# A change to a kernel

A Trainium2 kernel in raw Bass. Each change is traced through the code before it is run; then its result is given, and at the end why.

## The inputs

From the reference program:

~~~python
D_MODEL = 1024
BATCH = 1
SEQ = 512
DEPTH = 2
DEC_BATCH = 8
DEC_SEQ = 8
PAST_LEN = 256
PAGE_SIZE = 128
N_A = DEPTH // 2
N_B = DEPTH - N_A
CONV_W = 31
N_HEADS = 16
N_KV = 4
GROUP = N_HEADS // N_KV
HEAD_DIM = D_MODEL // N_HEADS
KV_W = N_KV * HEAD_DIM
Q_W = N_HEADS * HEAD_DIM
L_CMP = 32
STRIDE = 16
CMP_R = L_CMP // STRIDE
CMP_HID = 2 * HEAD_DIM
L_SEL = 64
TOP_N = 16
WINDOW = 512
Q_BLK = 128
D_FF = (8 * D_MODEL + 3 * 256 - 1) // (3 * 256) * 256
N_MOD = 6 * DEPTH + 4
EPS = 1e-6
FORCE = 1e3
NEG = -1e30
kernel_name = 'yoco_conformer_nsa_decoder_step'
~~~

The reference program's inputs, by name, type and shape:

~~~text
x_prompt: float32 [1, 512, 1024]
x_sample: float32 [8, 8, 1024]
cache_kv: float32 [20, 128, 4, 4, 64]
page_table: int32 [8, 2]
state_win: float32 [8, 256, 2, 4, 64]
state_conv: float32 [1, 8, 30, 1024]
c_prompt: float32 [1, 1024]
c_sample: float32 [8, 1024]
w_ada: float32 [1024, 16384]
b_ada: float32 [16384]
norm_g: float32 [2, 2, 1024]
conv_w_pw1: float32 [1, 1024, 2048]
conv_b_pw1: float32 [1, 2048]
conv_w_dw: float32 [1, 31, 1024]
conv_b_dw: float32 [1, 1024]
conv_ln_g: float32 [1, 1024]
conv_ln_b: float32 [1, 1024]
conv_w_pw2: float32 [1, 1024, 1024]
ffn_w_up: float32 [2, 1024, 5632]
ffn_w_down: float32 [2, 2816, 1024]
kv_norm_g: float32 [1024]
w_kv: float32 [1024, 1536]
w_cmp1: float32 [2, 32, 64, 128]
w_cmp2: float32 [2, 128, 64]
pe_cmp: float32 [2, 32, 64]
nsa_w_in: float32 [1, 1024, 1072]
nsa_w_o: float32 [1, 1024, 1024]
final_norm_g: float32 [1024]
~~~

## The kernel

This version passes the check below. Parts that the changes do not touch are left out, as marked.

~~~python
from contextlib import ExitStack
import concourse.bass as bass
from concourse import mybir
F32 = mybir.dt.float32
F32R = mybir.dt.float32r
I32 = mybir.dt.int32
ACT = mybir.ActivationFunctionType
ALU = mybir.AluOpType
AX = mybir.AxisListType
P = 128
D = 1024
DC = D // P
TP = 512
NB, NT = 8, 8
TS = NB * NT
T = TP + TS
HT = T // 2
CW = 31
# ... lines 19 to 24 left out
PAST = 256
NCS = (PAST + NT - LC) // ST + 1
PG = 128
NPG = PAST // PG
EPS = 1e-6
SCALE = HD ** -0.5
NKS = PAST + TS
# ... lines 32 to 37 left out
UNITS = []
# ... lines 39 to 51 left out
U_FFN = [len(UNITS), 0]
# ... lines 53 to 55 left out
U_IN = len(UNITS)
UNITS += [("in", 0, DC, _m * P, P) for _m in range(DC)] + [("in", 0, DC, D, 3 * NH)]
U_WO = len(UNITS)
UNITS += [("wo", 0, DC, _m * P, P) for _m in range(DC)]
U_FFN[1] = len(UNITS)
UNITS += _ffn_units(1)
NU = len(UNITS)
F_UNITS = 2 * FHC + DC
STEPS = (CW + 3) // 4
RING = 3
LOOP_PAIRS = 3
LOOPS = FHC // LOOP_PAIRS
assert 2 * LOOP_PAIRS % RING == 0
STRIP = 512
N_STRIP = 16 * D // STRIP
# ... lines 71 to 78 stand in the diff
PROMPTS = [(0, 1), (0, 3), (1, 3), (1, 1), (2, 1), (0, 2), (2, 3), (0, 0),
           (3, 3), (1, 0), (1, 2), (2, 0), (2, 2), (3, 1), (3, 2), (3, 0)]
SMP_FRONT = [2, 6, 7, 9, 10, 11, 12, 13]
SMP_BACK = [3, 8, 8, 10, 12, 12, 14, 15]
def KVI(n):
    return PROMPTS[n]
def _blocks(n):
    i = KVI(n)[1]
    return [(2, 0)] + [(br, kb) for br in range(2) for kb in range(i + 1)]
def _back(n):
    steps = len(_blocks(n))
    out = [("turn", n, 0)]
    for x_ in range(1, steps):
        out += [("turn", n, x_), ("prod", n, x_ - 1)]
    return out + [("prod", n, steps - 1)]
def _attention_plan():
# ... lines 95 to 100 left out
    for j in range(len(PROMPTS) + 1):
# ... lines 102 to 116 left out
        while n_old < len(old) or n_smp < len(smp):
# ... lines 118 to 143 left out
def build(nc, a, o, c):
    ctx = ExitStack()
    with ctx:
        sems = {}
        def S(name):
            if name not in sems:
                sems[name] = ctx.enter_context(nc.semaphore(name))
            return sems[name]
# ... lines 152 to 169 left out
        sqb = at("sqb", [P, DC, T], rH)
# ... lines 171 to 175 left out
        u_p = at("u_p", [P, DC, CW - 1 + TP], rF)
        u_s = at("u_s", [P, DC, CW - 1 + NT, NB], rF + DC * (CW - 1 + TP) * 4)
        y = at("y", [P, DC, T], rF + (DC * (CW - 1 + TP) + DC * NB * (CW - 1 + NT)) * 4)
        assert DC * (CW - 1 + TP) + DC * NB * (CW - 1 + NT) + DC * T <= 2 * FHC * T
        us4 = at("us4", [P, 4, (CW - 1 + NT) * NB], rF + (DC * (CW - 1 + TP) + DC * NB * (CW - 1 + NT) + DC * T) * 4)
        assert (DC * (CW - 1 + TP) + DC * NB * (CW - 1 + NT) + DC * T + 4 * NB * (CW - 1 + NT)) <= 2 * FHC * T
        rows0 = at("rows0", [P, 5, P], rF + DC * (CW - 1 + TP) * 4 + DC * NB * (CW - 1 + NT) * 4)
# ... lines 183 to 203 left out
        rA = region(RING_ADA * 4 * STRIP * 4)
        ada = at("ada", [P, RING_ADA, 4, STRIP], rA)
# ... lines 206 to 220 left out
        assert o3 + 1312 <= rA + RING_ADA * 4 * STRIP * 4
# ... lines 222 to 242 left out
        qs = at("qs", [P, 2, NB, G, NT], rS)
# ... lines 244 to 251 left out
        wdT = place("wdT", [P, CW * DC])
# ... lines 253 to 265 left out
        tmask = place("tmask", [P, NT])
# ... lines 267 to 283 left out
        def row_of(s_):
            return ada_rows[s_ >= STRIPS_FIRST + 2]
# ... lines 286 to 291 left out
        tile_done, tile_free = S("tile_done"), S("tile_free")
        ada_in = [S(f"ada_in{i}") for i in range(3)]
        ada_used, ada_row, ada_tr, ada_ev = S("ada_used"), S("ada_row"), S("ada_tr"), S("ada_ev")
# ... lines 295 to 300 left out
        def load_unit(sp, u, shift=0):
# ... lines 302 to 304 left out
            sp.dma_start(raw[:, slot, 0:K, 0:w], src[:, :, bass.ds(c0 + shift, w)]).then_inc(raw_in[slot], 16)
        def load_ada(sp, n):
            if n >= RING_ADA:
                sp.wait_ge(ada_used, n - RING_ADA + 1)
            c0, k0 = n // 2 * STRIP, n % 2 * 4
            sp.dma_start(ada[:, n % RING_ADA], wada[:, k0:k0 + 4, c0:c0 + STRIP]).then_inc(ada_in[n % RING_ADA], 16)
# ... lines 311 to 316 left out
        win_rows = a["state_win"].rearrange("b (q e) t h d -> b q e (t h d)", e=2)
# ... lines 318 to 320 left out
        wss = o["win_sample"].rearrange("b s t h d -> b s (t h d)")
        CMP_PLAN = {0: [], 1: [], 2: [("bias", 0), ("turn", 0), ("turn", 1)], 3: [("turn", 2), ("turn", 3)],
                    4: [("hidden", 0)], 5: [("keys", 0)], 6: [("turn", 4), ("turn", 5)], 7: [("turn", 6), ("turn", 7)],
                    8: [("hidden", 1)], 9: [("keys", 1)], 10: [("pairs", 0)], 11: [("prompt", 0), ("prompt_out", 0)]}
        RT_PLAN = {0: [], 1: [0], 2: [1, 2], 3: [3, 4], 4: [5, 6], 5: [7, 8], 6: [9, 10, 11], 7: [12, 13, 14]}
        def turned(eng, m):
            j = TURN[m]
            eng.wait_ge(S("pt_act") if j % 2 else S("pt_dve"), j // 2 + 1)
        def smp_done(eng):
            for par in range(2):
                mine = [b for b in range(NB) if TURN[("s_oturn", b, 0)] % 2 == par]
                if mine:
                    turned(eng, ("s_oturn", mine[-1], 0))
        block = ctx.enter_context(nc.Block())
        @block.sync
# ... lines 336 to 343 stand in the diff
                load_unit(sp, u)
            while n_ada < 2 * (STRIPS_FIRST + 2) + RING_ADA:
                load_ada(sp, n_ada)
                n_ada += 1
            u_next = RING
            for u in range(U_PW2):
                sp.wait_ge(lo_ready, u_next - RING + 1)
                load_unit(sp, u_next)
                u_next += 1
                for _k in range(2 * STRIP_PLAN[u]):
                    if n_ada < 2 * N_STRIP:
                        load_ada(sp, n_ada)
                        n_ada += 1
            while n_ada < 2 * N_STRIP:
                load_ada(sp, n_ada)
                n_ada += 1
            def plain(to):
                nonlocal u_next
                while u_next < to:
                    sp.wait_ge(lo_ready, u_next - RING + 1)
                    load_unit(sp, u_next)
                    u_next += 1
            for layer in range(2):
                if layer:
                    plain(U_WO)
                    for b in range(NB):
                        if b < 2:
                            sp.wait_ge(tile_done, U_WO)
                        elif b == 2:
                            sp.wait_ge(S("gs_dve"), 2)
                            sp.wait_ge(S("pt_pe"), TURN[("p_gates", 0, 0)] + 1)
                        else:
                            sp.wait_ge(S("s_pv"), b - 2)
                        for pg in range(NPG):
                            page = sp.value_load(pgt[0:1, b * NPG + pg:b * NPG + pg + 1], min_val=0,
                                                 max_val=a["cache_kv"].shape[0] - 1)
                            n = PG // 2
                            sp.dma_start(Cs[b % 3][pg * n:(pg + 1) * n],
                                         page_rows[bass.ds(page, 1), :, :, 512:1024].rearrange("n q e f -> (n q) e f"))\
                                .then_inc(S(f"s_in{b % 3}"), 16)
                        sp.dma_start(Cw[b % 3][:], win_rows[b]).then_inc(S(f"s_in{b % 3}"), 16)
                    sp.wait_ge(S("s_pv"), NB)
                    plain(U_WO + RING)
                for hf in range(2):
                    u0 = U_FFN[layer] + hf * F_UNITS
                    plain(u0)
                    n = 2 * LOOP_PAIRS
                    with sp.Fori(0, LOOPS) as i:
                        for k in range(n):
                            sp.wait_ge(lo_ready, i * n + (u0 + k - RING + 1))
                            load_unit(sp, u0 + k, shift=i * (LOOP_PAIRS * P))
# ... lines 395 to 398 left out
        def _(pool):
            def load_rows(bk):
# ... lines 401 to 406 left out
                else:
                    src = a["state_conv"].rearrange("l b t d -> (l b t) d")[120 * (bk - 5):120 * (bk - 4), :]
# ... lines 409 to 412 left out
            nc.gpsimd.memset(epst[:], EPS).then_inc(S("const"), 1)
            nc.gpsimd.memset(cpad[:], 0.0).then_inc(S("const"), 1)
            nc.gpsimd.memset(u_p[:, :, 0:CW - 1], 0.0).then_inc(S("const"), 1)
            for bk in range(5, 7):
                load_rows(bk)
            pool.dma_start(pgt[:], a["page_table"].rearrange("b n -> (b n)").unsqueeze(0)).then_inc(S("pg_in"), 16)
            nc.gpsimd.memset(wd4[:], 0.0).then_inc(S("wd4"), 1)
            pool.wait_ge(S("xi_pe"), 7)
            pool.wait_ge(S("wd4"), 1)
            nc.gpsimd.memset(us4[96:P, :, (CW - 4 + NT) * NB:], 0.0).then_inc(S("wd4"), 1)
            pool.wait_ge(S("wd4"), 2)
            pool.wait_ge(S("vec_dve"), 4 + 16)
            for j in range(DC):
                if j >= 2:
# ... lines 427 to 437 stand in the diff
            pool.dma_start(distc[:], c["distc"]).then_inc(S("cb_in"), 16)
            pool.dma_start(maskc[:], c["maskc"]).then_inc(S("cb_in"), 16)
            pool.dma_start(tmask[:], c["tmask"]).then_inc(S("cb_in"), 16)
            pool.dma_start(tabc[:], c["tabc"]).then_inc(S("cb_in"), 16)
            for h in range(NH):
                if h:
                    pool.wait_ge(S("slopes"), 2 * h)
                nc.gpsimd.memset(qsc[64 * (h % 2):64 * (h % 2) + 64, h // 2:h // 2 + 1], -SCALE / SLOPES[h]).then_inc(S("slopes"), 1)
                pool.wait_ge(S("slopes"), 2 * h + 1)
                nc.gpsimd.memset(slk[:, h:h + 1], SLOPES[h]).then_inc(S("slopes"), 1)
            w1 = a["w_cmp1"].rearrange("t (j l) d e -> t (l d) j e", l=2)
            pool.dma_start(w1k[:], w1[0]).then_inc(S("w1_in"), 16)
# ... lines 450 to 455 stand in the diff
                    page = pool.value_load(pgt[0:1, b * NPG + pg:b * NPG + pg + 1], min_val=0,
                                           max_val=a["cache_kv"].shape[0] - 1)
                    n = PG // 2
                    for e in range(2):
                        src = page_rows[bass.ds(page, 1), :, e, 0:512]
                        pool.dma_start(Cb[b % 2][pg * n:(pg + 1) * n, :, e, :],
                                       src.rearrange("n q (h d) -> (n q) h d", d=HD)).then_inc(S(f"cc_in{b % 2}"), 16)
            pool.wait_ge(S("st_ck"), sums_done(2))
            pool.dma_start(dist[:], c["dist"]).then_inc(S("dist_in"), 16)
            pool.wait_ge(S("hp_pe"), 3)
            pool.wait_ge(tile_free, U_KV + 10)
            for par in range(2):
                pool.dma_start(Ksw[64 * par:64 * par + 64], kvT[64 - 64 * par:128 - 64 * par, 0:4, 0:TP]).then_inc(S("ksw_in"), 16)
            for tb in range(5):
# ... lines 470 to 474 left out
                else:
                    pool.dma_start(kvs, stage[0:TS, 0, :]).then_inc(S("kv_out0"), 16)
                    pool.wait_ge(S("rt_ev"), 5 * tb + 5)
                    for b in range(NB):
                        pool.dma_start(wss[b, PAST:PAST + NT, :], winst[NT * b:NT * b + NT, 0, :]).then_inc(S("win_out"), 16)
            pool.wait_ge(tile_done, U_WO)
# ... lines 481 to 489 left out
                    for s in (0, 2, 4, 6, 1, 3, 5, 7):
                        nc.gpsimd.tensor_tensor(Pp[:, n % 2, s, 0:L], Pp[:, n % 2, s, 0:L],
                                                wgt[:, n % 2, s:s + 1].to_broadcast([P, L]), ALU.mult).then_inc(S("scaled"), 1)
                elif what == "s_weigh":
                    pool.wait_ge(S("s_wgt"), n + 1)
                    for br in range(2):
                        nc.gpsimd.tensor_tensor(Ps[:, n % 2, br, :], Ps[:, n % 2, br, :],
                                                wgtS[:, n % 2, 1 + br:2 + br].to_broadcast([P, NKS]),
                                                ALU.mult).then_inc(S("s_scaled"), 1)
            for tb in range(5):
                n = P if tb < 4 else TS
                pool.wait_ge(S("fe_act"), tb + 1)
                pool.wait_ge(S("fe_dve"), tb + 1)
                dst = o["y_prompt"][0, tb * P:(tb + 1) * P, :] if tb < 4 else o["y_sample"].rearrange("b t d -> (b t) d")
# ... lines 504 to 510 stand in the diff
            def split_hi(u, ub=None):
                if u >= NU:
                    return
                K, w = UNITS[u][2], UNITS[u][4]
                if ub is None:
                    act.wait_ge(raw_in[u % RING], 16 * (u // RING + 1))
                    if u >= RING:
                        act.wait_ge(tile_done, u - RING + 1)
                else:
                    i, n = ub
                    act.wait_ge(raw_in[u % RING], i * (16 * n // RING) + 16 * (u // RING + 1))
                    act.wait_ge(tile_done, i * n + (u - RING + 1))
                A(wh[:, u % RING, 0:K, 0:w], raw[:, u % RING, 0:K, 0:w], ACT.Copy).then_inc(hi_ready, 1)
            def strip_out(s_, turned):
                if s_ is not None:
                    act.wait_ge(ada_used, 2 * s_ + 2)
                    if s_:
                        act.wait_ge(ada_tr, s_)
                    A(row_of(s_)[:], ps[:, 6, :], ACT.Copy).then_inc(ada_row, 1)
                if turned is not None:
                    act.wait_ge(ada_tr, turned + 1)
                    for k in range(4):
                        q = 4 * turned + k
                        A(mods[:, q, :], ps[:, 7, 16 * k:16 * k + 9], ACT.Identity, bias=badaT[:, q:q + 1]).then_inc(ada_ev, 1)
# ... lines 535 to 544 left out
            def norm_hi(k):
                sh = NORMS[k][1]
                if k == 3:
                    act.wait_ge(tile_done, U_IN)
                if k < 5:
                    act.wait_ge(S("n_s"), 3 * k + 3)
                    A(Hh[:, :, TP:T], fs[:], ACT.Copy).then_inc(S("n_hi"), 1)
                for cc in range(DC):
                    act.wait_ge(S("n_t"), DC * k + cc + 1)
                    dst = Hh if k < 5 else xf
                    A(dst[:, cc, 0:TP], t2[:, cc % 2, 0:TP], ACT.Identity,
                      bias=mods[:, sh * DC + cc, 0:1]).then_inc(S("n_hi"), 1)
            act.dma_start(rows0[0:8, 4, :], a["c_prompt"].rearrange("b (k p) -> (b k) p", p=P)).then_inc(S("c_in"), 16)
            act.dma_start(rows0[8:72, 4, :], a["c_sample"].rearrange("b (k p) -> (b k) p", p=P)).then_inc(S("c_in"), 16)
            vrows = rows0[0:R_END, 0, :]
            at_row = 0
            for name, n in (("norm_g", 32), ("conv_b_pw1", 16), ("conv_b_dw", 8), ("conv_ln_g", 8),
                            ("conv_ln_b", 8), ("kv_norm_g", 8), ("final_norm_g", 8), ("pe_cmp", 32)):
                flat = a[name]
                dims = "abcd"[:len(flat.shape)]
                if len(dims) > 1:
# ... lines 566 to 575 stand in the diff
            act.wait_ge(S("const"), 4)
            A(cpad[:, :, 0:1 + NB], ps[:, 6, 0:72].rearrange("p (b k) -> p k b", k=DC), ACT.Copy).then_inc(S("vec_act"), 1)
            def block_out(bk):
                act.wait_ge(S("xi_pe"), bk + 1)
                n = xi_rows[bk]
                src = ps[:, 2 * ROW_BANK[bk] + 1, 0:4 * n].rearrange("p (c t) -> p c t", c=4)
                if bk < 5:
                    dst = x[:, 4:8, bk * P:bk * P + n]
                else:
                    dst = u_s[:, 4:8, 0:CW - 1, 4 * (bk - 5):4 * (bk - 4)].rearrange("p c t b -> p c b t")
                    src = src.rearrange("p c (b t) -> p c b t", b=4)
                A(dst, src, ACT.Copy).then_inc(S("xi_act"), 1)
            def square0(c0, c1):
                for cc in range(c0, c1):
                    A(sqb[:, cc, :], x[:, cc, :], ACT.Square).then_inc(S("st_sq"), 1)
# ... lines 591 to 595 left out
            strip_out(0, None)
            block_out(5)
            act.wait_ge(S("vec_dve"), 3)
            strip_out(1, 0)
# ... lines 600 to 603 left out
            strip_out(2, 1)
            strip_out(3, 2)
            strip_out(None, STRIPS_FIRST - 1)
            norm_hi(0)
            strip_out(STRIPS_FIRST, None)
            def sample_rows(j):
# ... lines 610 to 614 left out
                for g in range(4):
                    for sh in range(4):
                        n = (CW - 1 + NT - sh) * NB
                        A(us4[32 * sh:32 * sh + 32, g, 0:n], u_s[32 * g:32 * g + 32, j, sh:, :].rearrange("p t b -> p (t b)"),
                          ACT.Copy).then_inc(S("us4_in"), 1)
            def sample_out(j):
                act.wait_ge(S("cs_pe"), j + 1)
                A(y[:, j, TP:T].rearrange("p (b t) -> p t b", b=NB), ps[:, 7, TS:2 * TS].rearrange("p (t b) -> p t b", b=NB),
                  ACT.Identity, bias=vT[:, R_BDW + j:R_BDW + j + 1]).then_inc(S("cs_ev"), 1)
            s_ = STRIPS_FIRST + 1
            for j in range(DC):
                for k in range(2):
                    u = 2 * j + k
                    if u == 1 or STRIP_PLAN[u] > 1:
                        strip_out(s_, s_ - 1)
                        s_ += 1
                    if k == 1:
                        act.wait_ge(tile_done, u + 1)
                        if j >= 2:
                            act.wait_ge(tile_free, 2 * (j - 1))
                        else:
                            act.wait_ge(S("n_lo"), 9)
                        A(halves(t2[:, j % 2, :]), tile(u), ACT.Sigmoid,
                          bias=vT[:, R_B1 + DC + j:R_B1 + DC + j + 1]).then_inc(S("sig"), 1)
                    split_hi(u + SPLIT_AHEAD)
                    if u in CONV_AT:
                        sample_out(CONV_AT[u])
                    if STRIP_PLAN[u]:
                        strip_out(s_, s_ - 1)
# ... lines 644 to 655 stand in the diff
            A(stage[0:TS, 1, :].rearrange("p (b f) -> p b f", b=2), ps[0:TS, 2:4, :], ACT.Copy).then_inc(S("cr_ev"), 1)
            act.wait_ge(S("cr_ev"), 2)
            act.dma_start(o["conv_prompt"][0, 0], stage[0:CW - 1, 0, :]).then_inc(S("cr_out"), 16)
            for t in range(NT):
                act.dma_start(o["conv_sample"][0, :, CW - 1 - NT + t, :], stage[NB * t:NB * t + NB, 1, :]).then_inc(S("cr_out"), 16)
            act.wait_ge(S("ln_pe"), DC)
            A(halves(mu[:]), stats0, ACT.Copy, scale=1.0 / D).then_inc(S("ln_mu"), 1)
            for cc in range(DC):
                act.wait_ge(S("ln_yc"), cc + 1)
# ... lines 665 to 684 stand in the diff
            def ffn(layer):
                act.wait_ge(S("n_lo"), 9 * (2 if layer == 0 else 5))
                for hf in range(2):
                    u0 = U_FFN[layer] + hf * F_UNITS
                    q0 = (2 * layer + hf) * FHC
                    for p in range(FHC):
                        ua, q = u0 + 2 * p, q0 + p
                        t = t2[:, q % 2, :]
                        act.wait_ge(tile_done, ua + 1)
                        split_hi(ua + SPLIT_AHEAD)
                        if q >= 2:
                            act.wait_ge(S("ff_lo"), q - 1)
                        A(halves(t), tile(ua), ACT.Silu).then_inc(S("ff_silu"), 1)
                        split_hi(ua + 1 + SPLIT_AHEAD)
                        act.wait_ge(tile_free, ua + 2)
# ... lines 700 to 744 left out
            def rows_out(k):
# ... lines 746 to 751 left out
                if g3 == 0 and tb == 0:
                    act.wait_ge(S("cr_out"), 16 * (1 + NT))
# ... lines 754 to 759 left out
            for t in range(DC):
# ... lines 761 to 763 left out
                act.wait_ge(tile_done, u + 1)
# ... lines 765 to 778 left out
            def evacuate(m):
# ... lines 780 to 804 left out
                elif what == "s_oturn":
                    q = src[0:HD, 0:P].rearrange("p (c r t) -> p c r t", c=DC, r=2)
                    A(oTs[0:HD, :, NT * n:NT * n + NT], q[:, :, 0], ACT.Copy).then_inc(S("o_smp"), 1)
                    A(oTs[HD:P, :, NT * n:NT * n + NT], q[:, :, 1], ACT.Copy).then_inc(S("pt_act"), 1)
# ... lines 809 to 854 left out
        def _(dve):
# ... lines 856 to 863 left out
            def norm(k):
# ... lines 865 to 870 left out
                dve.wait_ge(ada_ev, 2 * max(4 * (sh + 1), 4 * (sc + 1)))
                V.scalar_tensor_tensor(acoef[:], mods[:, sc * DC:(sc + 1) * DC, :], 1.0,
                                       vT[:, g0:g0 + DC].unsqueeze(2).to_broadcast([P, DC, 1 + NB]),
                                       ALU.add, ALU.mult).then_inc(S("n_a"), 1)
# ... lines 875 to 879 left out
                def per_seq(ap):
                    return ap.unsqueeze(3).to_broadcast([P, DC, NB, NT])
# ... lines 882 to 889 left out
                V.tensor_tensor(f4, f4, per_seq(mods[:, sh * DC:(sh + 1) * DC, 1:]), ALU.add).then_inc(S("n_s"), 1)
# ... lines 891 to 895 left out
                def low(cc):
                    dve.wait_ge(S("n_hi"), 9 * k + cc + 2)
                    V.scalar_tensor_tensor(Hl[:, cc, 0:TP], t2[:, cc % 2, 0:TP], mods[:, sh * DC + cc, 0:1],
                                           Hh[:, cc, 0:TP].bitcast(F32), ALU.add, ALU.subtract).then_inc(S("n_lo"), 1)
# ... lines 900 to 909 left out
            def add_square(st, m):
# ... lines 911 to 915 left out
                V.tensor_tensor(mu[:], t2[:, 0, :] if m == 1 else mu[:], t2[:, m % 2, :], ALU.add).then_inc(S("st_add"), 1)
            def residual(rs, m, u):
                g = GATES[rs] * DC + m
                t = tile(u)
                dve.wait_ge(tile_done, u + 1)
                dve.wait_ge(x_upd, DC * rs + max(m - 1, 0))
                V.tensor_tensor(rtmp[:, m % 2, :].rearrange("p (b t) -> p b t", b=NB),
                                t[:, 1, HT - TS:HT].rearrange("p (b t) -> p b t", b=NB),
                                mods[:, g, 1:].unsqueeze(2).to_broadcast([P, NB, NT]), ALU.mult).then_inc(S("r_s"), 1)
                V.scalar_tensor_tensor(x[:, m, 0:HT], t[:, 0, :], mods[:, g, 0:1], x[:, m, 0:HT],
                                       ALU.mult, ALU.add).then_inc(S("r_p"), 1)
                V.scalar_tensor_tensor(x[:, m, HT:TP], t[:, 1, 0:TP - HT], mods[:, g, 0:1], x[:, m, HT:TP],
                                       ALU.mult, ALU.add).then_inc(tile_free, 1)
                dve.wait_ge(S("r_s"), DC * rs + m + 1)
                V.tensor_tensor(x[:, m, TP:T], x[:, m, TP:T], rtmp[:, m % 2, :], ALU.add).then_inc(x_upd, 1)
            for bk in range(7):
                if bk == 5:
                    dve.wait_ge(S("st_sq"), 1)
                    for cc in range(1, DC):
# ... lines 935 to 937 left out
                        V.tensor_tensor(sqb[:, 0, :], sqb[:, 0, :], sqb[:, cc, :], ALU.add).then_inc(S("st_a0"), 1)
# ... lines 939 to 942 left out
                    V.tensor_reduce(sel32[:], ident[:].rearrange("p (g c) -> p c g", c=32), AX.X, ALU.add).then_inc(S("vec_dve"), 1)
# ... lines 944 to 946 left out
                    for g in range(4):
                        for sh in range(4):
                            V.tensor_copy(wd4[32 * sh:32 * sh + 32, g, 0:(CW - sh + 3) // 4, :],
                                          wd_k[32 * g:32 * g + 32, sh:CW:4, :]).then_inc(S("vec_dve"), 1)
# ... lines 951 to 958 left out
                else:
                    dst = u_s[:, 0:4, 0:CW - 1, 4 * (bk - 5):4 * (bk - 4)].rearrange("p c t b -> p c b t")
# ... lines 961 to 969 left out
            for j in range(DC):
# ... lines 971 to 974 left out
                n0 = CW - 1
                V.scalar_tensor_tensor(u_p[:, j, n0:n0 + HT], ta[:, 0, :], b1, sg[:, 0:HT], ALU.add, ALU.mult).then_inc(S("glu_p"), 1)
                V.scalar_tensor_tensor(u_p[:, j, n0 + HT:n0 + TP], ta[:, 1, 0:TP - HT], b1, sg[:, HT:TP],
                                       ALU.add, ALU.mult).then_inc(S("glu_p"), 1)
                V.scalar_tensor_tensor(u_s[:, j, n0:, :].rearrange("p t b -> p b t"), ta[:, 1, TP - HT:HT].rearrange("p (b t) -> p b t", b=NB), b1,
                                       sg[:, TP:T].rearrange("p (b t) -> p b t", b=NB), ALU.add, ALU.mult).then_inc(tile_free, 2)
                split_lo(ua + 1 + SPLIT_AHEAD)
                dve.wait_ge(S("glu_p"), 2 * (j + 1))
                n0 = (CW + 1) * j
                acc, wj = [y[:, j, 0:TP], odd_sum], [wdT[:, k * DC + j:k * DC + j + 1] for k in range(3)]
                V.tensor_scalar(acc[0], u_p[:, j, 0:TP], wj[0], vT[:, R_BDW + j:R_BDW + j + 1],
                                ALU.mult, ALU.add).then_inc(taps, 1)
# ... lines 987 to 990 left out
                V.tensor_scalar(acc[1], u_p[:, j, 1:1 + TP], wj[1], None, ALU.mult).then_inc(taps, 1)
                dve.wait_ge(taps, n0 + 1)
                V.scalar_tensor_tensor(acc[0], u_p[:, j, 2:2 + TP], wj[2], acc[0], ALU.mult, ALU.add).then_inc(taps, 1)
                per = 4
                with dve.Fori(0, (CW - 3) // per) as i:
                    for k in range(3, 3 + per):
                        dve.wait_ge(taps, i * per + (n0 + k - 1))
                        V.scalar_tensor_tensor(acc[k % 2], u_p[:, j, bass.ds(i * per + k, TP)],
                                               wdT[:, bass.ds(i * (per * DC) + (k * DC + j), 1)], acc[k % 2],
                                               ALU.mult, ALU.add).then_inc(taps, 1)
                dve.wait_ge(taps, n0 + CW)
                V.tensor_tensor(acc[0], acc[0], acc[1], ALU.add).then_inc(taps, 1)
            dve.wait_ge(S("ln_mu"), 1)
            dve.wait_ge(S("cs_ev"), DC)
# ... lines 1005 to 1010 stand in the diff
            dve.wait_ge(S("ln_yc"), DC)
            def ln_t(cc):
                if cc >= 2:
                    dve.wait_ge(S("ln_s"), cc - 1)
                V.tensor_tensor(t2[:, cc % 2, :], y[:, cc, :], r[:], ALU.mult).then_inc(S("ln_t"), 1)
            ln_t(0)
            ln_t(1)
            for cc in range(DC):
                if cc + 2 < DC:
                    ln_t(cc + 2)
                dve.wait_ge(S("ln_hi"), cc + 1)
                V.tensor_tensor(Hl[:, cc, :], y[:, cc, :], Hh[:, cc, :].bitcast(F32), ALU.subtract).then_inc(S("ln_lo"), 1)
            dve.wait_ge(ada_ev, 4 * N_STRIP)
            for m in range(DC):
# ... lines 1025 to 1027 left out
            def ffn(layer):
                for hf in range(2):
                    u0 = U_FFN[layer] + hf * F_UNITS
                    q0 = (2 * layer + hf) * FHC
                    for p in range(FHC):
                        q = q0 + p
                        split_lo(u0 + 2 * p + SPLIT_AHEAD)
                        dve.wait_ge(tile_done, u0 + 2 * p + 2)
# ... lines 1036 to 1065 left out
            def cmp_pairs():
                dve.wait_ge(S("cr_out"), 16 * (1 + NT))
# ... lines 1068 to 1079 left out
            for f in range(12):
                u = U_KV + f
                dve.wait_ge(tile_done, u + 1)
# ... lines 1083 to 1108 left out
            dve.wait_ge(tile_done, u + 1)
# ... lines 1110 to 1112 left out
            def scores(n, a):
# ... lines 1114 to 1120 left out
                for par in range(2):
                    g = 2 * (a // 2) + par
                    s = 2 * g + a % 2
                    V.tensor_tensor_reduce(out=Pp[:, n % 2, s, 0:L], in0=ps[:, 2 * (k % 2) + par, 0:L], in1=dist[:, TP - L:TP],
                                           scale=SLOPES[G * kv + g], scalar=3.0e38, op0=ALU.add, op1=ALU.min,
                                           accum_out=nmin[:, n % 2, s:s + 1]).then_inc(S("sc"), 1)
            def cmp_scores(n):
# ... lines 1128 to 1130 left out
                for par in range(2):
                    V.tensor_tensor(z[:, par::2], ps[:, 2 * (k % 2) + par, 0:2 * NCP].rearrange("p (g c) -> p g c", g=2),
                                    distc[:, i, :].unsqueeze(1).to_broadcast([P, 2, NCP]), ALU.add).then_inc(S("sc"), 1)
# ... lines 1134 to 1139 left out
            def weights(n):
# ... lines 1141 to 1145 left out
                V.tensor_reduce(sums[:, n % 2, 8:12], z, AX.X, ALU.add).then_inc(W, 1)
# ... lines 1147 to 1157 left out
            def s_scores(b):
                k = SLOT[("s_score", b, 0)]
                bank, nm = 2 * (k % 2), nminS[:, b % 2, :]
# ... lines 1161 to 1166 left out
                V.tensor_tensor_reduce(out=Ps[:, b % 2, 0, :], in0=ps[:, bank, 0:NKS], in1=tabs[:, b, :],
                                       scale=1.0, scalar=3.0e38, op0=ALU.add, op1=ALU.min,
                                       accum_out=nm[:, 1:2]).then_inc(S("s_z"), 1)
                V.tensor_tensor(z, ps[:, bank, NKS:NKS + NCS], tabc[:], ALU.add).then_inc(S("s_z"), 1)
                V.tensor_tensor_reduce(out=Ps[:, b % 2, 1, :], in0=ps[:, bank + 1, 0:NKS], in1=tabs[:, b, :],
                                       scale=1.0, scalar=3.0e38, op0=ALU.add, op1=ALU.min,
# ... lines 1173 to 1185 left out
            def evacuate(m):
# ... lines 1187 to 1195 left out
                elif what == "s_gates":
                    tm = t2[:, 1, 0:3 * TS].rearrange("p (f t) -> p f t", t=NT)
                    V.tensor_tensor(tm, src[:, 0:3 * TS].rearrange("p (f t) -> p f t", t=NT),
                                    tmask[:].unsqueeze(1).to_broadcast([P, 3 * NB, NT]), ALU.mult).then_inc(S("pt_dve"), 1)
# ... lines 1200 to 1214 left out
                elif what == "s_oturn":
                    q = src[0:HD, 0:P].rearrange("p (c r t) -> p c r t", c=DC, r=2)
                    V.tensor_copy(oTs[0:HD, :, NT * n:NT * n + NT], q[:, :, 0]).then_inc(S("o_smp"), 1)
                    V.tensor_copy(oTs[HD:P, :, NT * n:NT * n + NT], q[:, :, 1]).then_inc(S("pt_dve"), 1)
# ... lines 1219 to 1270 left out
        def _(pe):
# ... lines 1272 to 1274 left out
            def dense(u, hi, lo, ready=None, tiles=1, midway=None):
# ... lines 1276 to 1279 left out
                for k in range(K):
# ... lines 1281 to 1284 left out
                    for v in range(u, u + tiles):
# ... lines 1286 to 1290 left out
                        if k == K - 1:
                            last.then_inc(tile_done, 1)
            def strip(s_):
                for hf in range(2):
                    n = 2 * s_ + hf
                    pe.wait_ge(ada_in[n % RING_ADA], 16 * (n // RING_ADA + 1))
                    if hf == 0 and s_:
                        pe.wait_ge(ada_row, s_)
                    for g in range(4):
                        last = M(ps[32 * g:32 * g + 32, 6, :], cpad[:, 4 * hf + g, :], ada[:, n % RING_ADA, g, :],
                                 start=(hf == 0), stop=(hf == 1))
                    last.then_inc(ada_used, 1)
            convs = 0
            def turn_strip(s_):
                pe.wait_ge(ada_row, s_ + 1)
                if convs:
                    pe.wait_ge(S("cs_ev"), convs)
                if s_:
                    pe.wait_ge(ada_ev, 4 * s_)
                for k in range(4):
                    last = M(ps[:, 7, 16 * k:16 * k + 9], row_of(s_)[:, P * k:P * k + P], sel[:], start=True, stop=True)
                last.then_inc(ada_tr, 1)
            def sum_chunk(src, cc, done, n=DC, bank=6):
                for h in range(2):
                    last = M(ps[:, bank + h, 0:HT], ones[:], src[:, h * HT:(h + 1) * HT], start=(cc == 0), stop=(cc == n - 1))
                last.then_inc(done, 1)
            def stat(st):
                pe.wait_ge(S("st_add"), 6 * st)
                sum_chunk(mu, 0, S("st_ck"), 2)
                pe.wait_ge(S("st_sq"), DC * (st + 1))
                sum_chunk(t2[:, (DC - 1) % 2, :], 1, S("st_ck"), 2)
# ... lines 1322 to 1327 left out
            tr(ps[:, 6, 0:72], rows0[0:72, 4, :]).then_inc(S("c_pe"), 1)
# ... lines 1329 to 1341 left out
            pe.wait_ge(S("vec_in"), 16 * 11)
            tr(ps[:, 7, 0:R_END], rows0[0:R_END, 0, :])
            tr(ps[:, 7, R_END:R_END + 124], rows0[0:124, 1, :])
            tr(ps[:, 7, R_END + 124:R_END + 248], rows0[0:124, 2, :])
            tr(ps[:, 7, 384:512], rows0[:, 3, :]).then_inc(S("vec_pe"), 1)
            pe.wait_ge(S("const"), 4)
            pe.wait_ge(S("vec_act"), 1)
            strip(0)
            block_in(5)
            pe.wait_ge(S("vec_dve"), 3)
            strip(1)
            turn_strip(0)
# ... lines 1354 to 1356 left out
            sum_chunk(sqb[:, 0, :], 0, S("st_ck"), 1, bank=4)
            block_in(6)
            for s_ in range(2, STRIPS_FIRST):
                strip(s_)
                turn_strip(s_ - 1)
            turn_strip(STRIPS_FIRST - 1)
            strip(STRIPS_FIRST)
# ... lines 1364 to 1366 left out
            s_ = STRIPS_FIRST + 1
            def next_strip():
                nonlocal s_
                strip(s_)
                turn_strip(s_ - 1)
                s_ += 1
            def sample_conv(j):
                pe.wait_ge(S("taps_in"), j + 1)
                pe.wait_ge(S("us4_in"), 16 * (j + 1))
                for i in range(STEPS):
                    for g in range(4):
                        last = M(ps[32 * g:32 * g + 32, 7, TS:2 * TS], taps4[:, j % 2, g, i, :],
                                 us4[:, g, 4 * i * NB:(4 * i + NT) * NB], start=(i == 0), stop=(i == STEPS - 1))
                last.then_inc(S("cs_pe"), 1)
            dense(0, Hh, Hl, normed(0), tiles=RING, midway=next_strip)
            for u in range(U_PW2):
                if u >= RING:
                    dense(u, Hh, Hl, midway=next_strip if STRIP_PLAN[u] > 1 else None)
                if u in CONV_AT:
                    pe.wait_ge(ada_ev, 4 * (s_ - 1))
                    sample_conv(CONV_AT[u])
# ... lines 1388 to 1399 stand in the diff
            for cc in range(DC):
# ... lines 1401 to 1420 stand in the diff
            pe.wait_ge(S("cr_ev"), 2)
            def updated(u0, K, hi, lo, st, ready, tiles):
                dense(u0, hi, lo, ready, tiles=tiles)
                for m in range(DC):
                    if m >= tiles:
                        dense(u0 + m, hi, lo)
                if st is not None:
                    stat(st)
            updated(U_PW2, DC, Hh, Hl, 1, ln_ready, RING)
            def ffn(layer, k):
                for hf in range(2):
                    u0 = U_FFN[layer] + hf * F_UNITS
                    q0 = (2 * layer + hf) * FHC
                    if hf == 0:
                        dense(u0, Hh, Hl, normed(k), tiles=RING)
# ... lines 1436 to 1554 left out
            def turn(m):
# ... lines 1556 to 1561 left out
                bank = free_turn(m)
                K = P if br < 2 else NCP
                for g in range(G):
                    src = Pp[:, n % 2, 2 * g + br, kb * P:(kb + 1) * P] if br < 2 else Pc[:, n % 2, g, :]
                    last = tr(ps[0:K, bank, g * P:(g + 1) * P], src)
# ... lines 1567 to 1582 left out
            def s_keys(m):
                _w, b, br = m
                bank = free_turn(m)
                pe.wait_ge(S(f"s_in{b % 3}"), 48 * (b // 3 + 1))
                rows_ = (Cs, Cw)[br]
                for kp in range(2):
                    for par in range(2):
                        q = (2 * kp + par) * P
                        last = tr(ps[:, bank, q:q + P], rows_[b % 3][:, par, kp * P:(kp + 1) * P])
                last.then_inc(S("pt_pe"), 1)
            def s_scores(b):
                k = SLOT[("s_score", b, 0)]
                bank = 2 * (k % 2)
# ... lines 1596 to 1600 left out
                for br in range(2):
                    for kv in range(NKV):
                        b64, o32 = 64 * (kv % 2), 32 * kv
                        M(ps[o32:o32 + 32, bank + br, 0:PAST], q[kv],
                          KT[b64:b64 + 64, br, kv // 2].rearrange("p e q -> p (e q)"), start=True, stop=True)
                    for kv in range(NKV):
                        b64, o32 = 64 * (kv % 2), 32 * kv
                        M(ps[o32:o32 + 32, bank + br, PAST:NKS], q[kv], kvT[b64:b64 + 64, 2 * br + kv // 2, TP:T],
                          start=True, stop=True)
                for kv in range(NKV):
                    b64, o32 = 64 * (kv % 2), 32 * kv
                    last = M(ps[o32:o32 + 32, bank, NKS:NKS + NCS], q[kv], kcT_s[b64:b64 + 64, kv // 2, b, :],
                             start=True, stop=True)
                last.then_inc(S("sc_pe"), 1)
            def s_turn(m):
# ... lines 1616 to 1619 left out
                bank = free_turn(m)
                for kb in range(3):
                    K = P if kb < 2 else TS
                    last = tr(ps[0:K, bank, kb * P:(kb + 1) * P], Ps[:, b % 2, br, kb * P:kb * P + K])
                if br == 0:
                    last = tr(ps[0:NCS, bank, 384:512], Pcs[:, b % 2, 0:NCS])
# ... lines 1626 to 1646 left out
            def s_out_turn(m):
                b = m[1]
                pe.wait_ge(S("o_free"), ORD[("sample", b)] + 1)
                bank = free_turn(m)
                tr(ps[0:HD, bank, 0:P], So[:]).then_inc(S("pt_pe"), 1)
# ... lines 1652 to 1655 left out
            for m in ATT:
# ... lines 1657 to 1675 left out
                elif what == "s_gates":
                    bank = free_turn(m)
                    pe.wait_ge(S("q_act"), DC + 1)
                    pe.wait_ge(S("expd_in"), 16)
                    for br in range(3):
                        last = M(ps[:, bank, TS * br:TS * br + TS], expd[:, br, :], t2[0:3 * NH, 0, TP:T], start=True, stop=True)
                    last.then_inc(S("pt_pe"), 1)
                elif what == "p_gates":
                    bank = free_turn(m)
                    for i in range(4):
                        last = tr(ps[:, bank, 48 * i:48 * i + 48], t2[0:3 * NH, 0, P * i:P * i + P])
                    last.then_inc(S("pt_pe"), 1)
                elif what == "vc":
                    bank = free_turn(m)
# ... lines 1690 to 1692 left out
                    for e_ in range(2):
                        for h in range(NKV):
                            q = NCS * (NKV * (2 * n + e_) + h)
                            last = M(ps[0:NCS, bank, e_ * 256 + HD * h:e_ * 256 + HD * h + HD],
# ... lines 1697 to 1718 left out
_OUTS = [("y_prompt", (1, 512, 1024)), ("y_sample", (8, 8, 1024)), ("kv_prompt", (4, 128, 4, 4, 64)),
         ("kv_sample", (8, 8, 4, 4, 64)), ("win_prompt", (1, 512, 2, 4, 64)), ("win_sample", (8, 264, 2, 4, 64)),
         ("conv_prompt", (1, 1, 30, 1024)), ("conv_sample", (1, 8, 30, 1024))]
def shape_constants():
# ... lines 1723 to 1730 left out
    row_h, row_t = np.arange(P) // NT, np.arange(P) % NT
# ... lines 1732 to 1734 left out
    tabs[:, :, :PAST] = (sl * (PAST + row_t[:, None] - pos[None, :]))[:, None, :]
    dn = row_t[:, None] - np.arange(NT)[None, :]
    tabs[:, :, PAST:] = FAR
    for b in range(NB):
        tabs[:, b, PAST + NT * b:PAST + NT * b + NT] = np.where(dn >= 0, sl * dn, FAR)
    tabc = sl * (PAST + row_t[:, None] - (ST * np.arange(NCS)[None, :] + LC - 1))
    expd = np.zeros((3 * NH, 3, P))
    for h in range(NH):
        for br in range(3):
            expd[3 * h + br, br, NT * h:NT * h + NT] = 1
# ... lines 1745 to 1747 left out
    return {"ident": np.eye(P).astype(f), "sel": sel.astype(f), "dist": dist.astype(f), "distc": distc.astype(f),
            "maskc": (dc[:, 0, :] >= 0).astype(f), "tmask": (row_t[:, None] == np.arange(NT)[None, :]).astype(f),
# ... lines 1750 to 1768 left out
~~~

## The check

Each version is built for the chip and then run in the instruction-level simulator with its race detector on. The run must end, and the outputs must be finite and agree with the reference within bounds. A version can fail by a data race, a semaphore race, a deadlock, NaN or inf, wrong values, a read of memory that it has not written, or a refusal by the build. The simulator fills memory that was never written with NaN and refuses most reads of bytes that still belong to an earlier tile. The race detector takes semaphore waits and drains, with what follows from them, as order. Queue order serves between TensorE's matmuls and transposes, except in the row-tile case below; on another engine it does not order a compute instruction's write after an earlier compute instruction's read, whatever the distance. It also counts as data races, when nothing orders them, two engines on one PSUM bank and 32-partition quadrant, reads included; two matmuls from different row tiles of one tiling mode into one bank and quadrant; and two Pool instructions in which different Q7 cores both read or both write the same 16 partitions, the cores being counted from each operand's start partition. A wait on an engine's compute instruction covers its earlier compute instructions. Most reads of SBUF or PSUM bytes last written under another tensor's name are refused, padding included.

## Change 1, to the kernel above

~~~diff
--- before.py
+++ after.py
@@ -71,8 +71,8 @@
 STRIPS_FIRST = 4
 ROW_BUF = [0, 1, 2, 3, 4, 0, 1]
 ROW_BANK = [0, 1, 2, 0, 1, 0, 1]
-STRIP_PLAN = [0, 0, 1] + [1, 1, 2, 1] * 3 + [1]
-STRIPS_TAIL, STRIPS_LN = 6, 3
+STRIP_PLAN = [0, 0, 1] + [1, 2] * 6 + [2]
+STRIPS_TAIL, STRIPS_LN = 4, 1
 assert len(STRIP_PLAN) == U_PW2
 assert STRIPS_FIRST + 2 + sum(STRIP_PLAN) + STRIPS_TAIL + STRIPS_LN == N_STRIP
 RING_ADA = 3
@@ -336,8 +336,12 @@
         def _(sp):
             sp.dma_start(ident[:], c["ident"]).then_inc(S("id_in"), 16)
             sp.dma_start(sel[:], c["sel"]).then_inc(S("id_in"), 16)
+            wd = a["conv_w_dw"].rearrange("a w (c p) -> (a w c) p", p=P)
+            for i in range(2):
+                sp.dma_start(rows0[0:124, 1 + i, :], wd[124 * i:124 * i + 124, :]).then_inc(S("vec_in"), 16)
+            sp.dma_start(rows0[:, 3, :], a["b_ada"].rearrange("(r p) -> r p", p=P)).then_inc(S("vec_in"), 16)
             n_ada = 0
-            while n_ada < RING_ADA:
+            while n_ada < RING_ADA + 3:
                 load_ada(sp, n_ada)
                 n_ada += 1
             for u in range(RING):
@@ -427,11 +431,6 @@
                     pool.wait_ge(S("cs_pe"), j - 1)
                 nc.gpsimd.tensor_tensor(taps4[:, j % 2], sel32[:].unsqueeze(1).unsqueeze(1).to_broadcast([P, 4, STEPS, 32]),
                                         wd4[:, :, :, j:j + 1].to_broadcast([P, 4, STEPS, 32]), ALU.mult).then_inc(S("taps_in"), 1)
-                if j == 0:
-                    pool.wait_ge(ada_used, 2 * STRIPS_FIRST + 4)
-                    pool.dma_start(o["conv_sample"][0, :, 0:CW - 1 - NT, :],
-                                   a["state_conv"][0, :, NT:CW - 1, :]).then_inc(S("thru"), 16)
-                    pool.dma_start(wss[:, 0:PAST, :], a["state_win"].rearrange("b s t h d -> b s (t h d)")).then_inc(S("thru"), 16)
             pool.wait_ge(tile_done, U_PW2 + 1)
             pool.wait_ge(ada_ev, 16 * DC)
             pool.dma_start(w2t[:], a["w_cmp2"].rearrange("t e d -> e t d")).then_inc(S("cb_in"), 16)
@@ -450,6 +449,15 @@
             pool.dma_start(w1v[:], w1[1]).then_inc(S("w1_in"), 16)
             pool.wait_ge(S("pg_in"), 16)
             for b in range(NB):
+                if b == 2:
+                    for n in range(1 + NB):
+                        pool.wait_ge(tile_done, U_FFN[0] + 6 * (n + 1))
+                        if n == 0:
+                            pool.dma_start(o["conv_sample"][0, :, 0:CW - 1 - NT, :],
+                                           a["state_conv"][0, :, NT:CW - 1, :]).then_inc(S("thru"), 16)
+                        else:
+                            pool.dma_start(wss[n - 1, 0:PAST, :],
+                                           a["state_win"][n - 1].rearrange("s t h d -> s (t h d)")).then_inc(S("thru"), 16)
                 if b >= 2:
                     pool.wait_ge(S("ct_pe"), b - 1)
                 for pg in range(NPG):
@@ -504,7 +512,7 @@
                 pool.dma_start(dst, stage[0:n, tb % 2, :]).then_inc(S(f"y_out{tb % 2}"), 16)
             pool.wait_ge(S("y_out0"), 48)
             pool.wait_ge(S("y_out1"), 32)
-            pool.wait_ge(S("thru"), 32)
+            pool.wait_ge(S("thru"), 16 * (1 + NB))
         @block.scalar
         def _(act):
             A = nc.scalar.activation
@@ -566,10 +574,6 @@
                     flat = flat.rearrange(f"{' '.join(dims)} -> ({' '.join(dims)})")
                 act.dma_start(vrows[at_row:at_row + n, :], flat.rearrange("(r p) -> r p", p=P)).then_inc(S("vec_in"), 16)
                 at_row += n
-            wd = a["conv_w_dw"].rearrange("a w (c p) -> (a w c) p", p=P)
-            for i in range(2):
-                act.dma_start(rows0[0:124, 1 + i, :], wd[124 * i:124 * i + 124, :]).then_inc(S("vec_in"), 16)
-            act.dma_start(rows0[:, 3, :], a["b_ada"].rearrange("(r p) -> r p", p=P)).then_inc(S("vec_in"), 16)
             act.wait_ge(S("c_in"), 32)
             A(rows0[0:72, 4, :], rows0[0:72, 4, :], ACT.Silu).then_inc(S("c_silu"), 1)
             act.wait_ge(S("c_pe"), 1)
@@ -644,12 +648,13 @@
                         s_ += 1
                     if u in ROWS_AT:
                         sample_rows(ROWS_AT[u])
-            for k in range(STRIPS_TAIL):
-                strip_out(s_, s_ - 1)
-                s_ += 1
-                if k == 1:
-                    sample_out(DC - 2)
+            strip_out(s_, s_ - 1)
+            sample_out(DC - 2)
+            strip_out(s_ + 1, s_)
+            strip_out(s_ + 2, s_ + 1)
             sample_rows(DC - 1)
+            strip_out(s_ + 3, s_ + 2)
+            s_ += STRIPS_TAIL
             sample_out(DC - 1)
             act.wait_ge(S("cr_pe"), 1)
             A(stage[0:CW - 1, 0, :].rearrange("p (b f) -> p b f", b=2), ps[0:CW - 1, 0:2, :], ACT.Copy).then_inc(S("cr_ev"), 1)
@@ -665,20 +670,15 @@
                 A(sqb[:, cc, :], y[:, cc, :], ACT.Square).then_inc(S("ln_sq"), 1)
                 if cc == 1:
                     strip_out(s_, s_ - 1)
-                    s_ += 1
-            act.wait_ge(S("ln_pe"), 2 * DC)
+            act.wait_ge(S("ln_pe"), 2 * DC - 2)
             A(halves(r[:]), stats0, ACT.Sqrt, scale=1.0 / D, bias=epst[:]).then_inc(S("ln_rms"), 1)
-            while s_ < N_STRIP:
-                strip_out(s_, s_ - 1)
-                s_ += 1
+            strip_out(None, N_STRIP - 1)
             for cc in range(DC):
                 act.wait_ge(S("ln_t"), cc + 1)
                 A(y[:, cc, :], t2[:, cc % 2, :], ACT.Silu, scale=vT[:, R_LNG + cc:R_LNG + cc + 1],
                   bias=vT[:, R_LNB + cc:R_LNB + cc + 1]).then_inc(S("ln_s"), 1)
                 act.wait_ge(S("ln_s"), cc + 1)
                 A(Hh[:, cc, :], y[:, cc, :], ACT.Copy).then_inc(S("ln_hi"), 1)
-                if cc == 1:
-                    strip_out(None, N_STRIP - 1)
             for m in range(DC):
                 split_hi(U_PW2 + m + SPLIT_AHEAD)
                 square(1, m)
@@ -1005,6 +1005,9 @@
             dve.wait_ge(taps, (CW + 1) * DC)
             for cc in range(DC):
                 V.tensor_tensor(y[:, cc, :], y[:, cc, :], mu[:], ALU.subtract).then_inc(S("ln_yc"), 1)
+            for cc in (4, 6):
+                dve.wait_ge(S("ln_sq"), cc + 2)
+                V.tensor_tensor(sqb[:, cc, :], sqb[:, cc, :], sqb[:, cc + 1, :], ALU.add).then_inc(S("ln_sq2"), 1)
             dve.wait_ge(S("ln_rms"), 1)
             V.reciprocal(r[:], r[:]).then_inc(S("ln_r"), 1)
             dve.wait_ge(S("ln_r"), 1)
@@ -1388,12 +1391,12 @@
                     convs += 1
                 if STRIP_PLAN[u]:
                     next_strip()
-            for k in range(STRIPS_TAIL):
-                next_strip()
-                if k == 1:
-                    pe.wait_ge(ada_ev, 4 * (s_ - 1))
-                    sample_conv(DC - 2)
-                    convs += 1
+            next_strip()
+            pe.wait_ge(ada_ev, 4 * (s_ - 1))
+            sample_conv(DC - 2)
+            convs += 1
+            next_strip()
+            next_strip()
             pe.wait_ge(tile_free, U_PW2)
             for cc in range(DC):
                 tr(ps[0:CW - 1, cc // 4, (cc % 4) * P:(cc % 4 + 1) * P], u_p[:, cc, TP:TP + CW - 1])
@@ -1401,20 +1404,23 @@
                 last = tr(ps[0:TS, 2 + cc // 4, (cc % 4) * P:(cc % 4 + 1) * P],
                           u_s[:, cc, CW - 1:, :].rearrange("p t b -> p (t b)"))
             last.then_inc(S("cr_pe"), 1)
+            strip(s_)
             pe.wait_ge(ada_ev, 4 * (s_ - 1))
             sample_conv(DC - 1)
             convs += 1
+            turn_strip(s_ - 1)
+            s_ += 1
             pe.wait_ge(S("cs_ev"), DC)
             for cc in range(DC):
                 pe.wait_ge(S("conv"), (CW + 1) * (cc + 1))
                 sum_chunk(y[:, cc, :], cc, S("ln_pe"), bank=4)
             next_strip()
             pe.wait_ge(S("ln_mu"), 1)
-            for cc in range(DC):
+            for cc in (0, 1, 2, 3, 4, 6):
                 pe.wait_ge(S("ln_sq"), cc + 1)
-                sum_chunk(sqb[:, cc, :], cc, S("ln_pe"), bank=4)
-            while s_ < N_STRIP:
-                next_strip()
+                if cc >= 4:
+                    pe.wait_ge(S("ln_sq2"), cc // 2 - 1)
+                sum_chunk(sqb[:, cc, :], cc, S("ln_pe"), 7, bank=4)
             turn_strip(N_STRIP - 1)
             def ln_ready(cc):
                 pe.wait_ge(S("ln_lo"), cc + 1)
~~~

### Trace

1. The hunks in diff order:
   - `STRIP_PLAN`, `STRIPS_TAIL` and `STRIPS_LN` change.
   - SP gains three loads into `rows0` rows 1-3 (`vec_in`), and loads six ada pieces before the raw units.
   - Pool loses the two pass-through DMAs at `j == 0`. It gains nine at `b == 2`, with the `thru` wait raised to 16 * (1 + NB).
   - ACT drops the three `rows0` loads, reorders its strip tail, and moves the later `strip_out` calls. Its second `ln_pe` wait becomes 2 * DC - 2.
   - DVE adds two pair sums in `sqb` (`ln_sq2`).
   - PE reorders its strip tail (banks 6 and 7; `ada_used`, `ada_tr`, `cs_pe`) and sums six `sqb` chunks instead of eight.

2. Strip counts. `[0, 0, 1] + [1, 2] * 6 + [2]` has 3 + 12 + 1 = 16 entries, which is U_PW2 (two units per `j`, DC = 8). The sum is 1 + 18 + 2 = 21. N_STRIP = 16 * 1024 / 512 = 32, and 4 + 2 + 21 + 4 + 1 = 32. Both assertions hold.

3. SP start. Loads n = 3, 4, 5 wait for `ada_used` 1, 2, 3 before any raw unit is loaded. Does an early strip need a raw unit? `ada_used` 3 comes from the first half of `strip(1)`, which needs `ada_row` 1 from `strip_out(0, None)`. The printed predecessors include the `c_*`, `vec_*`, `const`, `xi`, `st_sq` and `st_a0` steps, none of which needs a raw unit. Some ACT lines before `strip_out(0, None)` are left out, so this closes only on the printed lines. The `vec_in` total stays at 11 DMAs: eight from ACT and three from SP.

4. SP main loop. After trip u, n_ada = 15 + 2·cum(u), where cum(u) is the plan's running sum. At trip 3, cum = 2, so pieces 0..18 are loaded. PE's strips at u = 4 are 8 (pieces 16, 17) and 9 (pieces 18, 19). Piece 19 loads in trip 4, which waits for `lo_ready` 5 (unit 4, already split before its dense) and `ada_used` 17 (first half of strip 8). At the end n_ada = 57, and the seven remaining loads wait only on `ada_used`. No cycle arises here.

5. Strip indices through the loop. PE starts at s_ = 5. The midway call in `dense(0)` runs strip 5, and the 21 planned strips bring s_ to 27. ACT starts at 5, `u == 1` takes strip 5, and 21 more bring it to 27. With plan 2, ACT calls `strip_out` at the head of u and again after `sample_out`, matching PE's midway and trailing calls. The two sides agree on entering the tail.

6. First part of the tail.
   - PE runs `next_strip()`: strip 27, turn 26. It then waits for `ada_ev` 4 * 27 = 108, which ACT's `strip_out(27, 26)` supplies.
   - `sample_conv(DC - 2)` follows, and ACT's `sample_out(DC - 2)` raises `cs_ev` to 7.
   - PE's next call runs strip 28 and turn 27, whose `pe.wait_ge(S("cs_ev"), convs)` asks for 7. That is met, and ACT's `strip_out(28, 27)` answers.
   - Strip 29 and turn 28 pair with `strip_out(29, 28)`. After this `ada_row` = 30, `ada_tr` = 29 and `ada_ev` = 116.

7. Second part on PE. After the `cr_pe` transposes come `strip(s_)` with s_ = 30, a wait for `ada_ev` 4 * 29 = 116 (met), `sample_conv(DC - 1)`, `convs += 1`, and then `turn_strip(s_ - 1)`, which is turn 29. Inside it, `ada_row` 30 is met. Next is `if convs: pe.wait_ge(S("cs_ev"), convs)`. `convs` is read at the call and already includes the last convolution, so it is 8. The wait is for `cs_ev` ≥ 8.

8. Second part on ACT. The order is `strip_out(s_ + 2, s_ + 1)`, `sample_rows(DC - 1)`, `strip_out(s_ + 3, s_ + 2)`, `s_ += STRIPS_TAIL`, `sample_out(DC - 1)`. The fourth `strip_out` is (30, 29). It waits for `ada_used` 62 (met by `strip(30)`) and then runs `act.wait_ge(ada_tr, s_)` for 30. `ada_tr` rises once per `turn_strip`, so turns 0..28 give 29, and the thirtieth increment can come only from turn 29.

9. Could another instruction release either side? `cs_ev` is incremented only in `sample_out`, once per chunk. Seven have run, and the eighth, `sample_out(DC - 1)`, stands behind `strip_out(30, 29)` on ACT's own stream. Turn 29 stands behind the `cs_ev` wait on PE's stream. The Trainium skill describes each engine as having its own instruction stream, with semaphores as the only link, so neither can pass its wait. PE waits for ACT's eighth `cs_ev`, and ACT waits for PE's thirtieth `ada_tr`. In the earlier order ACT ran `sample_out(DC - 1)` right after `sample_rows(DC - 1)`, before any strip whose turn follows the last convolution on PE.

10. Is the failing count dependent on a left-out line? `CONV_AT` is not shown, but the code after the tail waits for `cs_ev` DC. Chunks 6 and 7 are handled in the tail, so `CONV_AT` covers chunks 0..5. Whatever its placement, `convs` counts one more than the `sample_out` calls ACT has made at that point.

11. Remaining places, briefly.
    - LN sums: the chunks are 0, 1, 2, 3, 4, 6 with n = 7, so cc = 6 sets stop. Chunks 4 and 6 hold pair sums guarded by `ln_sq2` 1 and 2. `ln_pe` reaches 8 + 6 = 14 = 2 * DC - 2.
    - The `thru` total is 9 * 16 = 144, equal to the new wait.
    - Pool's new DMAs lie after `tile_done` U_PW2 + 1, which is past the point where PE stops.

12. Weighing. The circular wait at turn 29 does not depend on timing, since both waits sit in fixed program order. The LN and pass-through changes come later and are never reached. No earlier printed access shows a race. The forecast is that PE and ACT stop for ever in the strip tail, and the others pile up behind them.

Verdict before the run: it deadlocks (chance of passing: 3 in 100).

### Result

The version deadlocked.

~~~text
DeadlockException: Deadlock detected!
simulate(): machine quiescent with 13 timeline(s) still parked — deadlock:
  Core 0: ACT waits for PE, PE waits for ACT.
  The program has branches, so an instruction said to be still to come may never run.
  Core 0: ACT is stuck at I-2181 (Activation, kernel.py:537): ada_tr (Sem112) is 29 and must be >= 30. PE I-8596 (Matmult, kernel.py:1314) would add 1, but comes 4 instructions after I-8592, where PE is stuck; 2 more instructions would add to it.
  Core 0: PE is stuck at I-8592 (EventSemaphore, just before kernel.py:1314): cs_ev (Sem175) is 7 and must be >= 8. ACT I-2188 (Activation, kernel.py:626) would add 1, but comes 5 instructions after 
~~~

## Trying a fix

Steps 7 to 9 found it: PE at `cs_ev` 7 of 8 is turn 29 after the last convolution, and ACT at `ada_tr` 29 of 30 is `strip_out(30, 29)`, placed before `sample_out(DC - 1)`. ACT must evacuate chunk 7 first; PE's new order can stay.

~~~diff
--- before.py
+++ after.py
@@ -654,7 +654,7 @@
             strip_out(s_ + 2, s_ + 1)
             sample_rows(DC - 1)
+            sample_out(DC - 1)
             strip_out(s_ + 3, s_ + 2)
             s_ += STRIPS_TAIL
-            sample_out(DC - 1)
             act.wait_ge(S("cr_pe"), 1)
             A(stage[0:CW - 1, 0, :].rearrange("p (b f) -> p b f", b=2), ps[0:CW - 1, 0:2, :], ACT.Copy).then_inc(S("cr_ev"), 1)
~~~

`sample_out(DC - 1)` needs `cs_pe` 8, which PE raises before turn 29, and gives `cs_ev` 8. Turn 29 then gives `ada_tr` 30 for strip 30's evacuation. Afterwards strip 31, turn 30 and turn 31 find `ada_row` 31 and 32 and `ada_ev` 120 and 124. Bank 7 is read only while PE waits. The pair sums and the moved Pool DMAs now run for the first time; their counts close, but left-out lines could hide a second fault. Chance of passing: 85 in 100.

The patched version passed the check.

The run confirms that moving `sample_out(DC - 1)` forward ends the circular wait, a cure; the patched version was not run on a chip. It gives up only ACT's order of the last two evacuations. "Bank 7 is read only while PE waits" is false: `strip_out(30, 29)` can read bank 7 while PE works in banks 4 to 6. The pair sums and Pool DMAs passed with the rest, not tested alone.

## Why change 1 failed

The rule comes from the code: `turn_strip` reads `convs` when it is called and, if it is nonzero, waits for that many `cs_ev`. A turn issued after `convs += 1` therefore needs ACT to have evacuated that convolution first.

In the version before the change, all six tail strips preceded the last convolution on PE, and ACT ran `sample_out(DC - 1)` right after `sample_rows(DC - 1)`.

A chip would hang too (not run).

The trace in hindsight. Steps 7 to 9 decided the case, and they hold.

Step 3 rested on left-out ACT lines before `strip_out(0, None)`, and step 10 on the unprinted `CONV_AT`. The failing run settles both as far as needed: it got past the start, and `cs_ev` stood at 7. Step 9's claim about who raises `cs_ev` held among the printed lines, and the message names `sample_out`'s instruction as the one that would raise it.

Step 11's later places were not reached in the failing run. The patched version ran them and passed.

To carry over. When work that shares a counted wait such as `convs` is reordered on two engines, recount that value at each call and check that the other engine's matching increment does not stand behind a wait which only that call, or a later instruction of its engine, can satisfy.
